# Transformer layer: prompt attention, paged decode attention and gated feed-forward

A Trainium2 kernel in raw Bass, and a series of changes to it. Each change is traced through the code, then its result is given.

The kernel runs one layer for a 1024-row prompt and eight single-row samples, with raw engine queues ordered only by counted semaphores. The prompt's attention goes through `PAIRS` head pairs, with scores, transposes and products passing between PE, ScalarE and DVE through `PSM` banks and two-slot buffers. The output projection, first norm and gated feed-forward follow, with operands split into high and low parts and multiplied as three products. The feed-forward loop of `NITER` = 7 trips also carries one sample's decode attention per trip: SP loads cache pages into the `KR` and `VR` rings, Pool multiplies keys, DVE reduces them, and PE applies `PR` to the values. The regions of `AR`, `ACC`, `WR` and `PSM` are reused across phases, so each overwrite relies on a wait that covers the last reader.

## The inputs

The reference program's inputs, by name, type and shape:

~~~text
x_prompt: float32 [1, 1024, 1024]
x_sample: float32 [8, 1, 1024]
cache_k: float32 [1, 320, 128, 8, 64]
cache_v: float32 [1, 320, 128, 8, 64]
cache_logf: float32 [1, 320, 128, 8]
state_pool: float32 [1, 8, 15, 512]
page_table: int32 [8, 32]
w_in: float32 [1, 1024, 2056]
b_f: float32 [1, 8]
w_pool: float32 [1, 4, 128, 128]
pool_scale: float32 [1, 512]
w_o: float32 [1, 1024, 1024]
ln1_g: float32 [1, 1024]
ln1_b: float32 [1, 1024]
w_gate: float32 [1, 1024, 2816]
w_up: float32 [1, 1024, 2816]
w_down: float32 [1, 2816, 1024]
ln2_g: float32 [1, 1024]
ln2_b: float32 [1, 1024]
~~~

## The kernel

This version passes the check below. Parts that the changes do not touch are left out, as marked.

~~~python
from contextlib import ExitStack
import numpy as np
import concourse.bass as bass
from concourse import mybir
F32 = mybir.dt.float32
F32R = mybir.dt.float32r
I32 = mybir.dt.int32
U32 = mybir.dt.uint32
ALU = mybir.AluOpType
ACT = mybir.ActivationFunctionType
AX = mybir.AxisListType
P = 128
D = 1024
KC = D // P
ROWS = 1024
RT = ROWS // P
NB = 8
H = 8
HD = 64
AW = H * HD
PAIRS = H // 2
STEPS = 2 * RT
GROUPS = 4
STATE = 15
NPAGE = 32
CH = 4
NCH = NPAGE // CH
POOL_PAGES = 320
DFF = 2816
FT = DFF // P
SCALE = HD ** -0.5
ALPHA = 2.0 ** 0.25
EPS = 1e-5
NEG = -1e30
HALF = 512
NWT = 3 * PAIRS + GROUPS
WS = 3
OC = 4
OCW = D // OC
NITER = (FT - 1) // 3
VALUES_AFTER = {1: (0,), 2: (1,), 3: (2,), 4: (3,), 5: (4,), 6: (5,), 7: (6, 7)}
class Chain:
    def __init__(self, eng, sem):
        self.eng, self.sem, self.n, self.base = eng, sem, 0, 0
    def __call__(self, ins):
        self.n += 1
        ins.then_inc(self.sem, 1)
        self.eng.wait_ge(self.sem, self.base + self.n)
    def iteration(self, i, per):
        self.before, self.per = self.n, per
        self.base, self.n = i * per + self.n, 0
    def after(self, times):
        assert self.n == self.per, (self.n, self.per)
        self.base, self.n = 0, self.before + self.per * times
def numbered(names):
    return {name: n for n, name in enumerate(names)}
def build(nc, t):
    ctx = ExitStack()
    with ctx:
        def sb(name, shape, dt=F32):
            return ctx.enter_context(nc.sbuf_tensor(name, shape, dt))
        def sem(name):
            return ctx.enter_context(nc.semaphore(name))
        XH = sb("XH", [P, KC, ROWS], F32R)
        XL = sb("XL", [P, KC, ROWS], F32R)
        WR = sb("WR", [P, WS, D])
        WH = sb("WH", [P, WS, D], F32R)
        WL = sb("WL", [P, WS, D], F32R)
        R2 = sb("R2", [P, 6, D], F32R)
        ACC = sb("ACC", [P, RT, D])
        AR = sb("AR", [P, 10 * D])
# ... lines 72 to 75 left out
        QB = sb("QB", [P, AW])
        SC = sb("SC", [P, NPAGE, H])
        PR = sb("PR", [P, NPAGE, H])
        GB = sb("GB", [P, NPAGE, H])
        PD = sb("PD", [P, 4, 32])
        PND = sb("PND", [P, 4, 32])
        PN = sb("PN", [P, H])
# ... lines 83 to 90 left out
        CS = sb("CS", [P, KC, NB])
        LNEW = sb("LNEW", [NB, NB, H])
# ... lines 93 to 109 left out
        PSM = ctx.enter_context(nc.psum_tensor("PSM", [P, 8, HALF], F32))
        negF_d = nc.dram_tensor("negF_d", (H, ROWS), F32).ap()
        q_d = nc.dram_tensor("q_d", (NB, AW), F32).ap()
        G_d = nc.dram_tensor("G_d", (NB, P, NPAGE * H), F32).ap()
        def pb(u):
            return PSM[:, 2 * (u % 2):2 * (u % 2) + 2, :].rearrange("p a n -> p (a n)")
        TB = PSM[:, 4:6, :].rearrange("p a n -> p (a n)")
        OB = PSM[:, 6, :]
# ... lines 118 to 123 left out
        L = [AR[:, n * D:(n + 1) * D] for n in (0, 1)]
        PT = [AR[:, n * D:(n + 1) * D] for n in (2, 3)]
        NF = [AR[:, n * D:(n + 1) * D] for n in (4, 5)]
        KST = AR[:, 6 * D:7 * D]
        VST = AR[:, 7 * D:8 * D]
        KN = AR[:, 8 * D:9 * D]
        VN = AR[:, 9 * D:10 * D]
        FRW = ROWS + NB
        fz, fa, fb, fnf = (AR[0:H, n * 1040:n * 1040 + FRW] for n in range(4))
        fone = AR[0:H, 4160:4160 + ROWS]
        LF, LS = ACC[:, 0:2, :], ACC[:, 2:4, :]
        GT = ACC[:, 4:6, :]
        scanmask = ACC[:, 6, :]
        cum = ACC[:, 7, 0:P]
        UW = ROWS + 16
        UB = [AR[:, n * UW:(n + 1) * UW] for n in range(3)]
        DB = AR[:, 3 * UW:3 * UW + ROWS]
        SN = AR[0:NB, 4160:4160 + NWT * P]
        at = 6 * D + 128
        UN = AR[0:STATE, at:at + AW]
        PROD = AR[0:NB, 7 * D:7 * D + AW]
        WP = AR[:, 7 * D + AW:8 * D].rearrange("p (g n) -> p g n", g=GROUPS)
        STT = AR[0:NB * STATE, 8 * D:8 * D + AW]
        RC = AR[:, 8 * D + 512:8 * D + 576].rearrange("p (g n) -> p g n", g=GROUPS)
        SEL = AR[0:NB * STATE, 8 * D + 576:8 * D + 608].rearrange("p (g n) -> p g n", g=GROUPS)
        SS = AR[:, 8 * D + 608:8 * D + 640].rearrange("p (g n) -> p g n", g=GROUPS)
        SD = AR[:, 8 * D + 640:8 * D + 672].rearrange("p (g n) -> p g n", g=GROUPS)
        SST = AR[:, 8 * D + 672:8 * D + 800].rearrange("p (j b) -> p j b", b=NB)
        KR = [AR[:, n * 2 * D:(n + 1) * 2 * D] for n in (0, 1)]
        VR = [AR[:, n * 2 * D:(n + 1) * 2 * D] for n in (2, 3)]
        LG, LB = AR[:, 8 * D:9 * D], AR[:, 9 * D:10 * D]
        GU = AR[:, 8 * D:9 * D]
        AM = AR[:, 9 * D:9 * D + AW]
        VS = AR[:, 9 * D + AW:10 * D]
        LG2, LB2 = WR[:, 0, :], WR[:, 1, :]
        TR = [AR[:, n * D:(n + 1) * D] for n in range(6)]
# ... lines 160 to 168 left out
        U = numbered(order)
# ... lines 170 to 173 left out
        T = numbered(torder)
# ... lines 175 to 177 left out
        O = numbered(oorder + ["sp", "sw"])
# ... lines 179 to 220 left out
        def _(sp):
            def pages(n, ring, slot, cache, done, used=None, count=None):
                numbers = [sp.value_load(page[0:1, bass.ds(n * CH + j, 1)], min_val=0, max_val=POOL_PAGES - 1)
                           for j in range(CH)]
                if used is not None:
                    sp.wait_ge(used, count)
                for j, p in enumerate(numbers):
                    sp.dma_start(ring[slot][:, j * AW:(j + 1) * AW],
                                 cache[bass.ds(p, 1), :, :].rearrange("a p n -> (a p) n")).then_inc(done[slot], 16)
            for dst, src in ((xs_raw, t["xsT"]), (wf_raw, t["wf"])):
                sp.dma_start(dst, src).then_inc(xswf_ld, 16)
            for e in range(KC + NWT):
# ... lines 233 to 236 left out
                if e == WS - 1:
                    for dst, src in ((bfc[:], t["bf"]), (scanmask, t["scanmask"]), (cum, t["cum"]),
                                     (ident[:], t["ident"]), (causal, t["causal"]), (psc[:], t["pscale"]),
                                     (page[:], t["page"]), (nmask, t["newmask"]), (blkmask[:], t["blkmask"])):
                        sp.dma_start(dst, src).then_inc(small_ld, 16)
                j = e - KC
                if j >= 2 and j % 3 == 2 and j // 3 < PAIRS:
# ... lines 244 to 256 left out
            for c in range(OC):
# ... lines 258 to 260 left out
                if c == 0:
# ... lines 262 to 265 left out
                    sp.wait_ge(vn_st, 16 * PAIRS)
                    sp.wait_ge(ob_free, O["sw"] + 1)
                    sp.dma_start(LG, t["ln1_g"].to_broadcast([P, D])).then_inc(ln1_ld, 16)
                    sp.dma_start(LB, t["ln1_b"].to_broadcast([P, D])).then_inc(ln1_ld, 16)
                    sp.dma_start(QB[:], q_d[0:1, :].to_broadcast([P, AW])).then_inc(qb_ld, 16)
                    sp.wait_ge(g_st, 16 * NB)
                    sp.wait_ge(small_ld, 16 * 9)
                    sp.wait_ge(cons_hi, 2)
                    sp.dma_start(GB[:].rearrange("p t h -> p (t h)"), G_d[0]).then_inc(gb_ld, 16)
                for n in (2 * c, 2 * c + 1):
                    if n >= 2:
                        pages(n, KR, n % 2, t["cache_k"], k_ld, k_red, n - 1)
                    else:
                        pages(n, KR, n % 2, t["cache_k"], k_ld)
            sp.wait_ge(k_mul, NCH)
            sp.dma_start(QB[:], q_d[1:2, :].to_broadcast([P, AW])).then_inc(qb_ld, 16)
            pages(0, VR, 0, t["cache_v"], v_ld)
            pages(1, VR, 1, t["cache_v"], v_ld)
            sp.wait_ge(wo_lo, OC)
            for s in range(WS):
                sp.dma_start(WR[:, s, :], t["ffn"][0, s]).then_inc(ffn_ld[s], 16)
            sp.wait_ge(m_max, 1)
            sp.dma_start(GB[:].rearrange("p t h -> p (t h)"), G_d[1]).then_inc(gb_ld, 16)
            sp.wait_ge(n1_b, RT)
            sp.wait_ge(vs_zero, 1)
            sp.dma_start(VS[0:NB, :], t["v_s"]).then_inc(vs_ld, 16)
# ... lines 292 to 294 left out
            def iteration(i, last):
                for k in range(9):
                    r, s = k // 3, k % 3
                    f = i * 3 + (1 + r)
                    nxt = f if s == 2 else f + 1
                    if not (last and r == 2 and s < 2):
                        sp.wait_ge(ffn_lo[s], nxt)
                        sp.dma_start(WR[:, s, :], t["ffn"][bass.ds(nxt, 1), s].rearrange("a p n -> (a p) n")
                                     ).then_inc(ffn_ld[s], 16)
                    if k < NCH:
                        n = i * NCH + (NCH + k)
                        pages(n, KR, k % 2, t["cache_k"], k_ld, k_red, n - 1)
                    for c in VALUES_AFTER.get(k, ()):
                        pages(i * NCH + (c + 2), VR, c % 2, t["cache_v"], v_ld, v_used, i * NCH + (c + 1))
                if not last:
                    sp.wait_ge(m_max, i + 2)
                    sp.dma_start(GB[:].rearrange("p t h -> p (t h)"),
                                 G_d[bass.ds(i + 2, 1)].rearrange("a p n -> (a p) n")).then_inc(gb_ld, 16)
                    sp.wait_ge(k_mul, i * NCH + 2 * NCH)
                    sp.dma_start(QB[:], q_d[bass.ds(i + 2, 1), :].to_broadcast([P, AW])).then_inc(qb_ld, 16)
            with sp.Fori(0, NITER - 1) as i:
                iteration(i, False)
            iteration(NITER - 1, True)
            for c in range(NCH - 2):
                pages(NITER * NCH + c + 2, VR, c % 2, t["cache_v"], v_ld, v_used, NITER * NCH + c + 1)
            for s in range(WS):
                sp.wait_ge(ffn_lo[s], FT)
            sp.dma_start(LG2, t["ln2_g"].to_broadcast([P, D])).then_inc(ln2_ld, 16)
            sp.dma_start(LB2, t["ln2_b"].to_broadcast([P, D])).then_inc(ln2_ld, 16)
            sp.wait_ge(v_used, NB * NCH)
            for k in range(KC):
                if k >= 6:
                    sp.wait_ge(t_used, k - 5)
                sp.dma_start(TR[k % 6], t["w_o"][k * P:(k + 1) * P, :]).then_inc(t_ld[k % 6], 16)
                if k == 5:
                    sp.wait_ge(hl_done, FT)
                    sp.wait_ge(am_full, NB)
                    for dst, src in ((xs1, t["xs"]), (sg, t["ln1_g"].to_broadcast([NB, D])),
                                     (sbeta, t["ln1_b"].to_broadcast([NB, D]))):
                        sp.dma_start(dst, src).then_inc(e_ld, 16)
            def tiles(i, first):
                for q, (r, s) in enumerate(((0, 0), (0, 1), (1, 0), (1, 1), (0, 2), (1, 2))):
                    used = (KC - 2 + q + 1 if q < 2 else q + 1) if first else i * 6 + (KC - 6 + q + 1)
                    sp.wait_ge(t_used, used)
                    sp.dma_start(TR[q], t["ffn"][bass.ds(i * 2 + r, 1), s].rearrange("a p n -> (a p) n")
                                 ).then_inc(t_ld[q], 16)
# ... lines 341 to 355 left out
        def _(pool):
# ... lines 357 to 367 left out
            pool.dma_start(negF_d, fnf[:, 0:ROWS]).then_inc(negF_st, 16)
            pool.wait_ge(ob_free, O["ft"] + 1)
            pool.dma_start(t["f_p"].rearrange("(i p) h -> p i h", p=P), f_rows[:, 0:RT, :]).then_inc(misc_st, 16)
            pool.dma_start(t["f_s"], f_rows[0:NB, RT, :]).then_inc(misc_st, 16)
# ... lines 372 to 404 left out
            def multiply(c, loaded, q_loaded):
                pool.wait_ge(k_ld[c % 2], loaded)
                if c == 0:
                    pool.wait_ge(qb_ld, q_loaded)
                keys = KR[c % 2].rearrange("p (j n) -> p j n", j=CH)
                pool.tensor_tensor(keys, keys, QB[:].rearrange("p (o n) -> p o n", o=1).to_broadcast([P, CH, AW]),
                                   ALU.mult).then_inc(k_mul, 1)
            def rest(s, n):
                pool.wait_ge(ffn_hi[s], n)
                pool.tensor_tensor(WL[:, s, :], WR[:, s, :], WH[:, s, :].bitcast(F32), ALU.subtract
                                   ).then_inc(ffn_lo[s], 1)
            for c in range(NCH):
                multiply(c, 64 * (c // 2 + 1), 16)
            for s in range(WS):
                rest(s, 1)
            for i in range(RT):
                pool.wait_ge(n1_g, i + 1)
                pool.tensor_tensor(ACC[:, i, :], ACC[:, i, :], LB, ALU.add).then_inc(n1_b, 1)
            pool.wait_ge(n1_b, RT)
            pool.memset(VS, 0.0).then_inc(vs_zero, 1)
            for s in range(2):
                rest(s, 2)
            def iteration(i, last):
                for k in range(9):
                    r, s = k // 3, k % 3
                    if k < NCH:
                        multiply(k, i * 256 + 64 * (4 + k // 2 + 1), i * 16 + 32)
                    if not (last and r == 2 and s < 2):
                        rest(s, i * 3 + (2 + r if s == 2 else 3 + r))
# ... lines 434 to 442 left out
                pool.dma_start(t["y_p"][i * P:(i + 1) * P, :], ACC[:, i, :]).then_inc(y_st, 16)
        @block.scalar
        def _(act):
            def entry_hi(e):
                act.wait_ge(raw_ld[e % WS], 16 * (e // WS + 1))
                j = e - KC
                if j >= WS:
                    act.wait_ge(pb_full, tile_use[j - WS] + 1)
                act.copy(XH[:, e, :] if j < 0 else WH[:, j % WS, :], WR[:, e % WS, :]).then_inc(ent_hi, 1)
            act.wait_ge(xswf_ld, 32)
            act.copy(xsH[:].rearrange("p k n -> p (k n)"), xs_raw).then_inc(small_hi, 1)
            act.copy(wfH[:].rearrange("p k n -> p (k n)"), wf_raw).then_inc(small_hi, 1)
            for e in range(KC + WS):
                entry_hi(e)
            act.wait_ge(small_ld, 16 * 9)
            act.copy(identR[:], ident[:]).then_inc(cons_hi, 1)
            act.copy(causalR[:], causal).then_inc(cons_hi, 1)
            act.wait_ge(f_z, 1)
            act.activation(fb, fa, ACT.Exp, scale=-1.0).then_inc(f_t, 1)
            act.wait_ge(f_u, 1)
            act.activation(fa, fnf, ACT.Ln).then_inc(f_l, 1)
            for p in range(PAIRS):
                uq, uk = U[("q", p)], U[("k", p)]
                ps = pb(uq)
# ... lines 467 to 487 left out
                for s in range(STEPS + 2):
# ... lines 489 to 495 left out
                    if 0 <= v < STEPS and v % 2:
                        w = (v % RT + 1) * P
                        act.wait_ge(tb_full, T[("t", p, v)] + 1)
                        if STEPS * p + v >= 2:
                            act.wait_ge(ob_full, O[("pv", p, v - 2)] + 1 if v >= 2 else O[("pv", p - 1, STEPS + v - 2)] + 1)
                        act.copy(PT[1][:, 0:w], TB[:, 0:w]).then_inc(tb_free, 1)
                act.wait_ge(tb_full, T[("ct", p)] + 1)
# ... lines 503 to 511 left out
            for c in range(OC):
# ... lines 513 to 515 left out
                src = WR[:, 0:2, :]
                act.copy((R2 if c % 2 else WH)[:, 0:2, :], src).then_inc(wo_hi, 1)
            def tile_hi(s, n, used, count):
                act.wait_ge(ffn_ld[s], n * 16)
                act.wait_ge(used, count)
                act.copy(WH[:, s, :], WR[:, s, :]).then_inc(ffn_hi[s], 1)
# ... lines 522 to 532 left out
                if i >= 3:
                    v = i - 3
                    act.wait_ge(tb_full, T[("x1", v)] + 1)
                    act.copy(XH[:, :, v * P:(v + 1) * P], TB.rearrange("p (k n) -> p k n", k=KC)).then_inc(x1_hi, 1)
                    act.mul(ACC[:, v, :], ACC[:, v, :], ALPHA).then_inc(n1_alpha, 1)
            def silu(f):
                act.wait_ge(g_full, f + 1)
                act.wait_ge(hl_done, f)
                act.activation(GU, PSM[:, 0:2, :].rearrange("p a n -> p (a n)"), ACT.Silu).then_inc(silu_done, 1)
            def hidden_hi(f, buf):
                act.wait_ge(gu_done, f + 1)
                act.copy(R2[:, 2 * buf, :], GU).then_inc(hh_done, 1)
            def exponentials(b):
                act.wait_ge(m_sub, b * 2 + 2)
                act.activation(PR[:], PR[:], ACT.Exp).then_inc(m_exp, 1)
                act.activation(PN[0:NB, :], lsub[:], ACT.Exp).then_inc(m_exp, 1)
            silu(0)
            tile_hi(0, 2, g_full, 1)
            hidden_hi(0, 0)
            tile_hi(1, 2, u_full, 1)
            def iteration(i, last):
                for r in range(3):
                    f = i * 3 + (1 + r)
                    silu(f)
                    if not (last and r == 2):
                        tile_hi(0, f + 2, g_full, f + 1)
                    if r == 0:
                        exponentials(i)
                    hidden_hi(f, (1 + r) % 3)
                    if not (last and r == 2):
                        tile_hi(1, f + 2, u_full, f + 1)
                    tile_hi(2, f + 1, d_full, f * 16)
            with act.Fori(0, NITER - 1) as i:
                iteration(i, False)
            iteration(NITER - 1, True)
            exponentials(NITER)
            for i in range(RT + 1):
                if i < RT:
# ... lines 571 to 573 left out
                    v = i - 1
                    act.wait_ge(n2_rs, v + 1)
                    act.activation(ACC[:, v, :], ACC[:, v, :], ACT.Identity, scale=rs[:, v, 0:1],
                                   bias=rs[:, v, 1:2]).then_inc(n2_y, 1)
            act.wait_ge(e_var, 1)
            act.activation(sd[0:NB, RT, 0:1], sd[0:NB, RT, 1:2], ACT.Sqrt).then_inc(e_sd, 1)
            def sample_silu(i):
                for r in range(2):
                    act.wait_ge(t_used, i * 6 + (KC + 2 * r + 2))
                    act.activation(hsilu[:, r, :], PSM[:, 4 + r, 0:NB], ACT.Silu).then_inc(e_silu, 1)
            with act.Fori(0, FT // 2) as i:
                sample_silu(i)
            act.wait_ge(e_var, 2)
            act.activation(sd[0:NB, RT, 0:1], sd[0:NB, RT, 1:2], ACT.Sqrt).then_inc(e_sd, 1)
        @block.tensor
        def _(pe):
            def claim(u):
                if u >= 2:
                    pe.wait_ge(pb_free, u - 1)
                return pb(u)
            def claim_tb(n):
                if n >= 1:
                    pe.wait_ge(tb_free, n)
                return TB
            def claim_ob(n):
                if n >= 1:
                    pe.wait_ge(ob_free, n)
                return OB
            PARTS = ((0, 0), (0, 1), (1, 0))
# ... lines 603 to 617 left out
            def turn(src, n=RT):
                for i in range(n):
                    ins = pe.transpose(TB[:, i * P:(i + 1) * P], src(i), ident[:])
                return ins
# ... lines 622 to 636 left out
            for p in range(PAIRS):
                project(3 * p, U[("q", p)])
                if p == 0:
                    pe.wait_ge(small_ld, 16 * 9)
                    pe.wait_ge(f_done, 1)
                    ob = claim_ob(O["ft"])
# ... lines 643 to 666 left out
                for s in range(STEPS + 2):
# ... lines 668 to 681 left out
                    if 0 <= v < STEPS:
                        claim_tb(T[("t", p, v)])
                        pe.wait_ge(e_done, STEPS * p + v + 1)
                        turn(lambda i: L[v % 2][:, i * P:(i + 1) * P], n=v % RT + 1).then_inc(tb_full, 1)
                    v = s - 2
# ... lines 687 to 695 left out
                claim_tb(T[("ct", p)])
                pe.wait_ge(ob_free, O[("pv", p, STEPS - 1)] + 1)
                turn(lambda i: KST[:, i * P:(i + 1) * P]).then_inc(tb_full, 1)
            def mixer(g):
                pe.wait_ge(d_done, g + 1)
                ps = claim(U[("w", g)])
                if g == 0:
                    pe.wait_ge(mix_ld, 16 * 4)
                for half in range(2):
                    hc = slice(half * HALF, (half + 1) * HALF)
                    ins = pe.matmul(ps[:, hc], WP[:, g, :], DB[:, hc], start=True, stop=True)
                ins.then_inc(pb_full, 1)
                claim_tb(T[("un", g)])
                pe.transpose(TB[0:STATE, 0:P], UB[0][:, UW - STATE:UW], ident[:]).then_inc(tb_full, 1)
# ... lines 710 to 729 left out
            for c in range(OC):
# ... lines 731 to 733 left out
                for i in range(RT + (3 if c == OC - 1 else 0)):
                    if i < RT:
                        ps = claim(U[("o", c, i)])
                        for k in range(KC):
                            if c == 0 and i == 0:
                                pe.wait_ge(cat_lo, k + 1)
                            for n, (a, b) in enumerate(PARTS):
                                ins = pe.matmul(ps[:, 0:OCW], (XH, XL)[a][:, k, i * P:(i + 1) * P], wo[b][:, k, :],
                                                start=(k == 0 and n == 0), stop=(k == KC - 1 and n == 2))
                        ins.then_inc(pb_full, 1)
                    if c == OC - 1 and i >= 3:
                        v = i - 3
                        claim_tb(T[("x1", v)])
                        pe.wait_ge(n1_b, v + 1)
                        turn(lambda k: ACC[:, v, k * P:(k + 1) * P]).then_inc(tb_full, 1)
            def product(s, bank, f, done):
                pe.wait_ge(ffn_lo[s], f + 1)
                out = PSM[:, bank:bank + 2, :].rearrange("p a n -> p (a n)")
                for k in range(KC):
                    for n, (a, b) in enumerate(PARTS):
                        for half in range(2):
                            hc = slice(half * HALF, (half + 1) * HALF)
                            ins = pe.matmul(out[:, hc], (WH, WL)[a][:, s, k * P:(k + 1) * P], (XH, XL)[b][:, k, hc],
                                            start=(k == 0 and n == 0), stop=(k == KC - 1 and n == 2))
                ins.then_inc(done, 1)
            def down(f, buf):
                pe.wait_ge(ffn_lo[2], f + 1)
                pe.wait_ge(hl_done, f + 1)
                for n in range(2 * RT):
                    i, half = n // 2, n % 2
                    pe.wait_ge(d_free, f * 16 + (n + 1))
                    for m, (a, b) in enumerate(PARTS):
                        ins = pe.matmul(PSM[:, 4 + n % 2, :], R2[:, 2 * buf + a, i * P:(i + 1) * P],
                                        (WH, WL)[b][:, 2, half * HALF:(half + 1) * HALF],
                                        start=(m == 0), stop=(m == 2))
                    ins.then_inc(d_full, 1)
            def maximum(b):
                pe.wait_ge(m_max, b + 1)
                pe.transpose(PSM[0:H, 6, 0:P], mxp[:], ident[:]).then_inc(m_t, 1)
            def spread_maximum(b):
                pe.wait_ge(m_dg, b + 1)
                pe.matmul(PSM[:, 7, 0:H], ones[0:H, :], dg[:], start=True, stop=True).then_inc(m_b, 1)
            def denominator(b):
                pe.wait_ge(m_sum, b * 2 + 2)
                pe.matmul(PSM[:, 7, 16:17], PD[:].rearrange("p a n -> p (a n)"), ones[:, 0:1], start=True, stop=False)
                pe.matmul(PSM[:, 7, 16:17], PND[:].rearrange("p a n -> p (a n)"), ones[:, 0:1],
                          start=False, stop=True).then_inc(den_full, 1)
            def values(c, loaded):
                pe.wait_ge(v_ld[c % 2], loaded)
                last = c == NCH - 1
                if last:
                    pe.matmul(PSM[0:H, 6, :], PN[:], VS, start=False, stop=False, skip_group_check=True)
                for j in range(CH):
                    ins = pe.matmul(PSM[32 * j:32 * j + H, 6, :], PR[:, c * CH + j, :], VR[c % 2][:, j * AW:(j + 1) * AW],
                                    start=(c == 0), stop=last, skip_group_check=True)
                ins.then_inc(v_used, 1)
            def to_columns(b):
                pe.wait_ge(am_done, b + 1)
                pe.wait_ge(den_inv, b + 1)
                for c in range(AW // P):
                    ins = pe.matmul(PSM[:, 7, 32 + c:33 + c], AM[:, c * P:(c + 1) * P], ones[:, 0:1], start=True, stop=True)
                ins.then_inc(am_full, 1)
            pe.wait_ge(consts, 4)
            claim_ob(O["sw"] + 1)
# ... lines 798 to 805 left out
            def iteration(i, last):
                for k in range(9):
                    r, s = k // 3, k % 3
                    f = i * 3 + (1 + r)
                    if s == 0:
                        pe.wait_ge(silu_done, f)
                        product(0, 0, f, g_full)
                    elif s == 1:
                        pe.wait_ge(gu_done, f)
                        product(1, 2, f, u_full)
                    else:
                        down(f - 1, r)
                    if k == 0:
                        spread_maximum(i)
                    if k == 1:
                        denominator(i)
                        pe.wait_ge(vs_ld, 16)
                    for c in VALUES_AFTER.get(k, ()):
                        values(c, i * 256 + 64 * (c // 2 + 1))
                to_columns(i)
                maximum(i + 1)
# ... lines 827 to 834 left out
            to_columns(NITER)
            pe.wait_ge(am_cs, NB)
            pe.wait_ge(gu_done, FT)
            mix = PSM[0:NB, 0:2, :].rearrange("p a n -> p (a n)")
# ... lines 839 to 873 left out
        def _(dve):
            link = Chain(dve, dve_chain)
            def entry_lo(e):
                dve.wait_ge(ent_hi, e + 1)
                j = e - KC
                hi = XH[:, e, :] if j < 0 else WH[:, j % WS, :]
                dve.tensor_tensor(XL[:, e, :] if j < 0 else WL[:, j % WS, :], WR[:, e % WS, :], hi.bitcast(F32),
                                  ALU.subtract).then_inc(ent_lo, 1)
# ... lines 882 to 913 left out
            for p in range(PAIRS):
# ... lines 915 to 920 left out
                if p == 0:
                    dve.wait_ge(ob_full, O["ft"] + 1)
                    link(dve.tensor_copy(f_rows[:, 0:RT, :].rearrange("p i h -> p (i h)"), OB[:, 0:RT * H]))
                    dve.tensor_copy(f_rows[0:NB, RT, :], OB[0:NB, RT * H:(RT + 1) * H]).then_inc(ob_free, 1)
                ps = pb(U[("k", p)])
                for hh in range(2):
# ... lines 927 to 932 left out
                if p == 0:
                    dve.wait_ge(ob_full, O["c"] + 1)
                    for m in range(2):
                        ls = LS[:, m, :].rearrange("p (h k) -> p h k", h=H)
                        tot = OB[:, m * H:(m + 1) * H].rearrange("p (h o) -> p h o", o=1).to_broadcast([P, H, P])
                        ins = dve.tensor_tensor(ls, tot, ls, ALU.subtract)
                    ins.then_inc(ob_free, 1)
                entry_lo(KC + WS + 3 * p)
                dve.wait_ge(pb_full, U[("v", p)] + 1)
# ... lines 942 to 953 left out
                for s in range(STEPS + 2):
                    if s < STEPS:
# ... lines 956 to 960 left out
                        if STEPS * p + s >= 2:
                            dve.wait_ge(tb_full, T[("t", p, s - 2) if s >= 2 else ("t", p - 1, STEPS + s - 2)] + 1)
                        dve.tensor_tensor_reduce(L[s % 2][:, 0:w], pb(u)[:, 0:w], NF[hh][:, 0:w], -SCALE, 3e38,
                                                 ALU.add, ALU.min, negm[:, s % 2:s % 2 + 1]).then_inc(pb_free, 1)
                    v = s - 1
                    if 0 <= v < STEPS:
                        if v % 2 == 0:
                            w = (v % RT + 1) * P
                            dve.wait_ge(tb_full, T[("t", p, v)] + 1)
                            if STEPS * p + v >= 2:
                                dve.wait_ge(ob_full, O[("pv", p, v - 2) if v >= 2 else ("pv", p - 1, STEPS + v - 2)] + 1)
                            dve.tensor_copy(PT[0][:, 0:w], TB[:, 0:w]).then_inc(tb_free, 1)
                        dve.wait_ge(e_done, STEPS * p + v + 1)
                        if STEPS * p + v >= 2:
                            dve.wait_ge(ob_free, O[("pv", p, v - 2) if v >= 2 else ("pv", p - 1, STEPS + v - 2)] + 1)
                        dve.reciprocal(rinv[:, v % 2:v % 2 + 1], rsum[:, v % 2:v % 2 + 1]).then_inc(inv_done, 1)
                    v = s - 2
                    if v >= 0:
                        hh, i = v // RT, v % RT
                        dve.wait_ge(ob_full, O[("pv", p, v)] + 1)
                        dve.wait_ge(inv_done, STEPS * p + v + 1)
                        dve.tensor_scalar(KST[:, i * P + hh * HD:i * P + hh * HD + HD], OB[:, 0:HD],
                                          rinv[:, v % 2:v % 2 + 1], None, ALU.mult).then_inc(ob_free, 1)
            entry_lo(KC + NWT - 1)
            def finish_group(g):
                dve.wait_ge(pb_full, U[("w", g)] + 1)
                if g == 0:
                    dve.wait_ge(g_st, 16 * NB)
                dve.tensor_scalar(ACC[:, GROUPS + g, :], pb(U[("w", g)]), psc[:, g:g + 1], None, ALU.mult
                                  ).then_inc(pb_free, 1)
                dve.wait_ge(tb_full, T[("un", g)] + 1)
                dve.tensor_copy(UN[:, g * P:(g + 1) * P], TB[0:STATE, 0:P]).then_inc(tb_free, 1)
# ... lines 993 to 1022 left out
            dve.tensor_tensor(SS, OB[:, 0:GROUPS * NB].rearrange("p (g b) -> p g b", g=GROUPS), us, ALU.add
                              ).then_inc(ob_free, 1)
            dve.wait_ge(ob_free, O["sp"] + 1)
            for g in range(GROUPS):
                ins = dve.scalar_tensor_tensor(out=SD[:, g, :], in0=SS[:, g, :], scalar=0.5 ** (g + 1), in1=us[:, g, :],
# ... lines 1028 to 1030 left out
            for g in range(GROUPS):
                ins = dve.tensor_scalar(CS[:, GROUPS + g, :], OB[:, g * NB:(g + 1) * NB], psc[:, g:g + 1], None, ALU.mult)
            ins.then_inc(ob_free, 1)
            dve.wait_ge(pb_free, U[("sn", 1)] + 1)
            qkv = SN[:, 0:3 * PAIRS * P].rearrange("b (p c n) -> b c p n", p=PAIRS, c=3)
# ... lines 1036 to 1044 left out
            def output_lo(c):
                dve.wait_ge(wo_hi, c + 1)
                hi, lo = (R2[:, 0:2, :], R2[:, 2:4, :]) if c % 2 else (WH[:, 0:2, :], WL[:, 0:2, :])
                dve.tensor_tensor(lo, WR[:, 0:2, :], hi.bitcast(F32), ALU.subtract).then_inc(wo_lo, 1)
            def output(c, i):
                u = U[("o", c, i)]
                dve.wait_ge(pb_full, u + 1)
                cols = ACC[:, i, c * OCW:(c + 1) * OCW]
                dve.scalar_tensor_tensor(out=cols, in0=cols, scalar=ALPHA, in1=pb(u)[:, 0:OCW],
                                         op0=ALU.mult, op1=ALU.add).then_inc(pb_free, 1)
            def reduce_keys(c, multiplied):
                dve.wait_ge(k_mul, multiplied)
                dve.tensor_reduce(SC[:, c * CH:(c + 1) * CH, :].rearrange("p j h -> p (j h)"),
                                  KR[c % 2].rearrange("p (a n) -> p a n", n=HD), AX.X, ALU.add).then_inc(k_red, 1)
            def statistics(i, rows, src, done):
                for half in range(2):
                    ins = dve.bn_stats(st[0:rows, half, :], src[:, half * HALF:(half + 1) * HALF])
                link(ins)
                link(dve.bn_aggr(mv[0:rows, i, :], st[0:rows, :, :].rearrange("p a n -> p (a n)")))
                dve.tensor_scalar(sd[0:rows, i, 1:2], mv[0:rows, i, 1:2], EPS, None, ALU.add).then_inc(done, 1)
            def inverse(i, rows, done):
                link(dve.reciprocal(rs[0:rows, i, 0:1], sd[0:rows, i, 0:1]))
                dve.scalar_tensor_tensor(out=rs[0:rows, i, 1:2], in0=mv[0:rows, i, 0:1], scalar=-1.0,
                                         in1=rs[0:rows, i, 0:1], op0=ALU.mult, op1=ALU.mult).then_inc(done, 1)
# ... lines 1069 to 1079 left out
            for s in range(RT + 3):
                if s < RT:
                    output(OC - 1, s)
                    dve.wait_ge(pb_free, U[("o", OC - 1, s)] + 1)
                    statistics(s, P, ACC[:, s, :], n1_var)
                if 1 <= s <= RT:
# ... lines 1086 to 1102 left out
            def row_maximum(b):
                dve.wait_ge(k_red, b * NCH + NCH)
                dve.wait_ge(gb_ld, b * 16 + 16)
                link(dve.scalar_tensor_tensor(out=SC[:], in0=SC[:], scalar=SCALE, in1=GB[:], op0=ALU.mult, op1=ALU.add))
                link(dve.tensor_reduce(mxp[:], SC[:].rearrange("p t h -> p h t"), AX.X, ALU.max))
                dve.tensor_tensor(mxp[0:NB, :], mxp[0:NB, :], LNEW[:, bass.ds(b, 1), :].rearrange("p o h -> p (o h)"),
                                  ALU.max).then_inc(m_max, 1)
            def head_maximum(b):
                dve.wait_ge(m_t, b + 1)
                link(dve.tensor_reduce(gm[:], PSM[0:H, 6, 0:P], AX.X, ALU.max))
                dve.tensor_scalar(dg[:], ident[0:H, 0:H], gm[:], None, ALU.mult).then_inc(m_dg, 1)
            def subtract_maximum(b):
                dve.wait_ge(m_b, b + 1)
                link(dve.tensor_copy(Mb[:], PSM[:, 7, 0:H]))
                dve.tensor_tensor(PR[:], SC[:], Mb[:].rearrange("p (o h) -> p o h", o=1).to_broadcast([P, NPAGE, H]),
                                  ALU.subtract).then_inc(m_sub, 1)
                dve.tensor_tensor(lsub[:], LNEW[:, bass.ds(b, 1), :].rearrange("p o h -> p (o h)"), Mb[0:NB, :],
                                  ALU.subtract).then_inc(m_sub, 1)
            def sum_probabilities(b):
                dve.wait_ge(m_exp, b * 2 + 2)
                link(dve.tensor_reduce(psum_row[:], PR[:].rearrange("p t h -> p h t"), AX.X, ALU.add))
                for dst, src, rows in ((PD, psum_row, P), (PND, PN, NB)):
                    dve.tensor_copy(dst[0:rows, :, 0:H], src[0:rows, :].rearrange("p (o h) -> p o h", o=1
                                    ).to_broadcast([rows, 4, H])).then_inc(m_sum, 1)
            def invert_denominator(b):
                dve.wait_ge(den_full, b + 1)
                dve.reciprocal(rden[:], PSM[:, 7, 16:17]).then_inc(den_inv, 1)
            def own_heads(b):
                dve.wait_ge(v_used, b * NCH + NCH)
                dve.wait_ge(den_inv, b + 1)
                dve.scalar_tensor_tensor(out=AM.rearrange("p (h n) -> p h n", h=H),
                                         in0=PSM[:, 6, :].rearrange("p (h n) -> p h n", h=H), scalar=rden[:],
                                         in1=blkmask[:].rearrange("p (h o) -> p h o", o=1).to_broadcast([P, H, HD]),
                                         op0=ALU.mult, op1=ALU.mult).then_inc(am_done, 1)
            def keep_columns(b):
                dve.wait_ge(am_full, b + 1)
                dve.tensor_copy(CS[:, 0:AW // P, bass.ds(b, 1)].rearrange("p k o -> p (k o)"), PSM[:, 7, 32:32 + AW // P]
                                ).then_inc(am_cs, 1)
            def gate_times_up(f):
                dve.wait_ge(silu_done, f + 1)
                dve.wait_ge(u_full, f + 1)
                dve.tensor_tensor(GU, GU, PSM[:, 2:4, :].rearrange("p a n -> p (a n)"), ALU.mult).then_inc(gu_done, 1)
            def hidden_lo(f, buf):
                dve.wait_ge(hh_done, f + 1)
                dve.tensor_tensor(R2[:, 2 * buf + 1, :], GU, R2[:, 2 * buf, :].bitcast(F32), ALU.subtract
                                  ).then_inc(hl_done, 1)
            def add_down(f):
                dve.wait_ge(d_free, f * 16 + 2)
                for n in range(2 * RT):
                    i, half = n // 2, n % 2
                    cols = ACC[:, i, half * HALF:(half + 1) * HALF]
                    dve.wait_ge(d_full, f * 16 + (n + 1))
                    dve.tensor_tensor(cols, cols, PSM[:, 4 + n % 2, :], ALU.add).then_inc(d_free, 1)
            row_maximum(0)
# ... lines 1157 to 1163 left out
            def iteration(i, last):
                for k in range(9):
                    r, s = k // 3, k % 3
                    f = i * 3 + (1 + r)
                    if k == 0:
                        subtract_maximum(i)
                    elif k == 1:
                        sum_probabilities(i)
                    elif k == 2:
                        invert_denominator(i)
                    if s == 1:
                        gate_times_up(f)
                    if s == 2:
                        hidden_lo(f, (1 + r) % 3)
                        if k == 8:
                            row_maximum(i + 1)
                            own_heads(i)
                        add_down(f - 1)
                    if k == 0:
                        dve.wait_ge(m_sub, i * 2 + 2)
                    if k < NCH:
                        reduce_keys(k, i * NCH + (NCH + k + 1))
                keep_columns(i)
                head_maximum(i + 1)
            LINKS = 5
            with dve.Fori(0, NITER - 1) as i:
                link.iteration(i, LINKS)
                iteration(i, False)
            link.after(NITER - 1)
# ... lines 1193 to 1212 left out
            def sample_norm(residual, out, n, vectors, done, product):
                link(dve.scalar_tensor_tensor(out=xs2, in0=residual, scalar=ALPHA, in1=product,
                                              op0=ALU.mult, op1=ALU.add))
                statistics(RT, NB, xs2, e_var)
                dve.wait_ge(e_sd, n)
                inverse(RT, NB, e_rs)
                dve.wait_ge(e_rs, n)
                link(dve.tensor_scalar(xs2, xs2, rs[0:NB, RT, 0:1], rs[0:NB, RT, 1:2], ALU.mult, ALU.add))
                dve.wait_ge(*vectors)
                link(dve.tensor_tensor(xs2, xs2, sg, ALU.mult))
                dve.tensor_tensor(out, xs2, sbeta, ALU.add).then_inc(done, 1)
# ... lines 1224 to 1229 left out
            with dve.Fori(0, FT // 2) as i:
                for r in range(2):
                    dve.wait_ge(e_silu, i * 2 + (r + 1))
                    if r == 0:
                        dve.wait_ge(t_used, i * 6 + KC)
                    dve.tensor_tensor(hid[:, r, :], hsilu[:, r, :], PSM[:, 4 + r, NB:2 * NB], ALU.mult).then_inc(e_hid, 1)
            dve.wait_ge(t_used, KC + 3 * FT)
            sample_norm(xs1, xs2, 2, (e_vec_ld, 32), e_y, mix)
def kernel(x_prompt, x_sample, cache_k, cache_v, cache_logf, state_pool, page_table, w_in, b_f, w_pool, pool_scale,
# ... lines 1239 to 1241 left out
    def chunked(a):
        return a.reshape(KC, P, -1).transpose(1, 0, 2)
    def tiles(a, width):
        c = chunked(a)
        return c.reshape(P, KC, -1, width).transpose(2, 0, 1, 3).reshape(-1, P, KC * width)
# ... lines 1247 to 1290 left out
    t = {name: nc.dram_tensor(name, a.shape, mybir.dt.from_np(a.dtype), kind="ExternalInput").ap()
         for name, a in arrays.items()}
    for name, shape in outs.items():
        t[name] = nc.dram_tensor(name, shape, F32, kind="ExternalOutput").ap()
# ... lines 1295 to 1302 left out
~~~

## The check

Each version is built for the chip and then run in the instruction-level simulator with its race detector on. The run must end, and the outputs must be finite and agree with the reference within bounds. A version can fail by a data race (a PSUM bank conflict among them), a semaphore race, a deadlock, NaN or inf, wrong values, a read of memory that it has not written, or a refusal by the build. The simulator fills memory that was never written with NaN and refuses most reads of bytes that still belong to an earlier tile.

## Change 1, to the kernel above

~~~diff
--- before.py
+++ after.py
@@ -420,7 +420,6 @@
             for i in range(RT):
                 pool.wait_ge(n1_g, i + 1)
                 pool.tensor_tensor(ACC[:, i, :], ACC[:, i, :], LB, ALU.add).then_inc(n1_b, 1)
-            pool.wait_ge(n1_b, RT)
             pool.memset(VS, 0.0).then_inc(vs_zero, 1)
             for s in range(2):
                 rest(s, 2)
@@ -539,8 +538,10 @@
                 act.wait_ge(g_full, f + 1)
                 act.wait_ge(hl_done, f)
                 act.activation(GU, PSM[:, 0:2, :].rearrange("p a n -> p (a n)"), ACT.Silu).then_inc(silu_done, 1)
-            def hidden_hi(f, buf):
+            def hidden_hi(f, buf, d_used):
                 act.wait_ge(gu_done, f + 1)
+                if d_used is not None:
+                    act.wait_ge(d_full, d_used)
                 act.copy(R2[:, 2 * buf, :], GU).then_inc(hh_done, 1)
             def exponentials(b):
                 act.wait_ge(m_sub, b * 2 + 2)
@@ -548,7 +549,7 @@
                 act.activation(PN[0:NB, :], lsub[:], ACT.Exp).then_inc(m_exp, 1)
             silu(0)
             tile_hi(0, 2, g_full, 1)
-            hidden_hi(0, 0)
+            hidden_hi(0, 0, None)
             tile_hi(1, 2, u_full, 1)
             def iteration(i, last):
                 for r in range(3):
@@ -558,7 +559,7 @@
                         tile_hi(0, f + 2, g_full, f + 1)
                     if r == 0:
                         exponentials(i)
-                    hidden_hi(f, (1 + r) % 3)
+                    hidden_hi(f, (1 + r) % 3, i * 48 + 16 * max(r - 1, 0))
                     if not (last and r == 2):
                         tile_hi(1, f + 2, u_full, f + 1)
                     tile_hi(2, f + 1, d_full, f * 16)
@@ -580,6 +581,8 @@
             def sample_silu(i):
                 for r in range(2):
                     act.wait_ge(t_used, i * 6 + (KC + 2 * r + 2))
+                    if r == 0:
+                        act.wait_ge(e_hid, i * 2)
                     act.activation(hsilu[:, r, :], PSM[:, 4 + r, 0:NB], ACT.Silu).then_inc(e_silu, 1)
             with act.Fori(0, FT // 2) as i:
                 sample_silu(i)
@@ -741,7 +744,7 @@
                                 ins = pe.matmul(ps[:, 0:OCW], (XH, XL)[a][:, k, i * P:(i + 1) * P], wo[b][:, k, :],
                                                 start=(k == 0 and n == 0), stop=(k == KC - 1 and n == 2))
                         ins.then_inc(pb_full, 1)
-                    if c == OC - 1 and i >= 3:
+                    if i >= 3:
                         v = i - 3
                         claim_tb(T[("x1", v)])
                         pe.wait_ge(n1_b, v + 1)
@@ -772,6 +775,7 @@
                 pe.transpose(PSM[0:H, 6, 0:P], mxp[:], ident[:]).then_inc(m_t, 1)
             def spread_maximum(b):
                 pe.wait_ge(m_dg, b + 1)
+                pe.wait_ge(am_cs, b)
                 pe.matmul(PSM[:, 7, 0:H], ones[0:H, :], dg[:], start=True, stop=True).then_inc(m_b, 1)
             def denominator(b):
                 pe.wait_ge(m_sum, b * 2 + 2)
@@ -971,8 +975,6 @@
                                 dve.wait_ge(ob_full, O[("pv", p, v - 2) if v >= 2 else ("pv", p - 1, STEPS + v - 2)] + 1)
                             dve.tensor_copy(PT[0][:, 0:w], TB[:, 0:w]).then_inc(tb_free, 1)
                         dve.wait_ge(e_done, STEPS * p + v + 1)
-                        if STEPS * p + v >= 2:
-                            dve.wait_ge(ob_free, O[("pv", p, v - 2) if v >= 2 else ("pv", p - 1, STEPS + v - 2)] + 1)
                         dve.reciprocal(rinv[:, v % 2:v % 2 + 1], rsum[:, v % 2:v % 2 + 1]).then_inc(inv_done, 1)
                     v = s - 2
                     if v >= 0:
@@ -1113,6 +1115,7 @@
                 dve.tensor_scalar(dg[:], ident[0:H, 0:H], gm[:], None, ALU.mult).then_inc(m_dg, 1)
             def subtract_maximum(b):
                 dve.wait_ge(m_b, b + 1)
+                dve.wait_ge(v_used, b * NCH)
                 link(dve.tensor_copy(Mb[:], PSM[:, 7, 0:H]))
                 dve.tensor_tensor(PR[:], SC[:], Mb[:].rearrange("p (o h) -> p o h", o=1).to_broadcast([P, NPAGE, H]),
                                   ALU.subtract).then_inc(m_sub, 1)
@@ -1130,6 +1133,7 @@
             def own_heads(b):
                 dve.wait_ge(v_used, b * NCH + NCH)
                 dve.wait_ge(den_inv, b + 1)
+                dve.wait_ge(am_full, b)
                 dve.scalar_tensor_tensor(out=AM.rearrange("p (h n) -> p h n", h=H),
                                          in0=PSM[:, 6, :].rearrange("p (h n) -> p h n", h=H), scalar=rden[:],
                                          in1=blkmask[:].rearrange("p (h o) -> p h o", o=1).to_broadcast([P, H, HD]),
@@ -1179,8 +1183,6 @@
                             row_maximum(i + 1)
                             own_heads(i)
                         add_down(f - 1)
-                    if k == 0:
-                        dve.wait_ge(m_sub, i * 2 + 2)
                     if k < NCH:
                         reduce_keys(k, i * NCH + (NCH + k + 1))
                 keep_columns(i)
~~~

This adds waits on `d_full`, `e_hid`, `am_cs`, `v_used` and `am_full`, drops Pool's `n1_b` wait and DVE's `ob_free` and `m_sub` waits, and issues the `x1` transposes under `i >= 3` for every `c`. Two things are to be checked: whether each `x1` transpose's `n1_b` count can arrive where PE waits, and whether the `VS` memset follows all reads of `LB`.

At `c = 0` the loop over `i` reaches `i = 3`, where PE waits for `n1_b` at 1. Pool raises `n1_b` when it adds `LB` to a normalised row of `ACC`, and `statistics` takes a row only after `output(OC - 1, s)`, which needs products that PE issues in the pass `c = 3`. PE cannot get there: one fault. `VS` is the upper half of `LB`, and the memset follows eight additions with no wait: another.

Both lie behind the loop over `PAIRS`, where DVE breaks first. At `p = 0`, `s = 2`, the `tensor_scalar` for `v = 0` reads `rinv[:, 0:1]`; at `s = 3` the `reciprocal` for `v = 2` writes that column. The reader raises only `ob_free`, whose wait is gone. The printed waits left are `tb_full`, `e_done` at 3, and `ob_full` at the count that the reader itself waited for. None follows the read, so this is a data race on `rinv`. On a chip, VectorE's strict FIFO with two operations in between would keep the read first; the detector asks for a semaphore.

Verdict: it fails with a data race.

Result: the version failed with a data race.

~~~text
RaceCondition: Single-core race (core 0)
WRITE(rinv) without proper synchronization with prior op READ(rinv) which is DVE instruction #56, but this WRITE is only synchronized with DVE instructions through #54.
Prior Instruction I-9824 : DVE TensorScalarPtr wait:S[inv_done]>=1 out=[dt.float32@AR_set+6144:[[10240, 128], [1, 64]]] in=[dt.float32@PSM_set+3072:[[4096, 128], [1, 64]], dt.float32@rinv_set:[[2, 128], [1, 1]]] op0=AluOpType.mult reverse0=False op1=AluOpType.bypass reverse1=False apply_transpose=False is_tensor_scalar_addr=False is_scalar_tensor_tensor=False is_tensor_tensor_scan=False negate_second_output=False  update:S[ob_free]++1
Current Instruction I-9832 : DVE Reciprocal wait:S[e_done]>=3 out=[dt.float32@rinv_set:[[2, 128], [1, 1]]] in=[dt.float32@rsum_set:[[2, 128], [1, 1]]]  update:S[inv_done]++1
~~~

## Change 2, to the kernel above

~~~diff
--- before.py
+++ after.py
@@ -539,8 +539,10 @@
                 act.wait_ge(g_full, f + 1)
                 act.wait_ge(hl_done, f)
                 act.activation(GU, PSM[:, 0:2, :].rearrange("p a n -> p (a n)"), ACT.Silu).then_inc(silu_done, 1)
-            def hidden_hi(f, buf):
+            def hidden_hi(f, buf, d_used):
                 act.wait_ge(gu_done, f + 1)
+                if d_used is not None:
+                    act.wait_ge(d_full, d_used)
                 act.copy(R2[:, 2 * buf, :], GU).then_inc(hh_done, 1)
             def exponentials(b):
                 act.wait_ge(m_sub, b * 2 + 2)
@@ -548,7 +550,7 @@
                 act.activation(PN[0:NB, :], lsub[:], ACT.Exp).then_inc(m_exp, 1)
             silu(0)
             tile_hi(0, 2, g_full, 1)
-            hidden_hi(0, 0)
+            hidden_hi(0, 0, None)
             tile_hi(1, 2, u_full, 1)
             def iteration(i, last):
                 for r in range(3):
@@ -558,7 +560,7 @@
                         tile_hi(0, f + 2, g_full, f + 1)
                     if r == 0:
                         exponentials(i)
-                    hidden_hi(f, (1 + r) % 3)
+                    hidden_hi(f, (1 + r) % 3, i * 48 + 16 * max(r - 1, 0))
                     if not (last and r == 2):
                         tile_hi(1, f + 2, u_full, f + 1)
                     tile_hi(2, f + 1, d_full, f * 16)
@@ -580,6 +582,8 @@
             def sample_silu(i):
                 for r in range(2):
                     act.wait_ge(t_used, i * 6 + (KC + 2 * r + 2))
+                    if r == 0:
+                        act.wait_ge(e_hid, i * 2)
                     act.activation(hsilu[:, r, :], PSM[:, 4 + r, 0:NB], ACT.Silu).then_inc(e_silu, 1)
             with act.Fori(0, FT // 2) as i:
                 sample_silu(i)
@@ -772,6 +776,7 @@
                 pe.transpose(PSM[0:H, 6, 0:P], mxp[:], ident[:]).then_inc(m_t, 1)
             def spread_maximum(b):
                 pe.wait_ge(m_dg, b + 1)
+                pe.wait_ge(am_cs, b)
                 pe.matmul(PSM[:, 7, 0:H], ones[0:H, :], dg[:], start=True, stop=True).then_inc(m_b, 1)
             def denominator(b):
                 pe.wait_ge(m_sum, b * 2 + 2)
@@ -1113,6 +1118,7 @@
                 dve.tensor_scalar(dg[:], ident[0:H, 0:H], gm[:], None, ALU.mult).then_inc(m_dg, 1)
             def subtract_maximum(b):
                 dve.wait_ge(m_b, b + 1)
+                dve.wait_ge(v_used, b * NCH)
                 link(dve.tensor_copy(Mb[:], PSM[:, 7, 0:H]))
                 dve.tensor_tensor(PR[:], SC[:], Mb[:].rearrange("p (o h) -> p o h", o=1).to_broadcast([P, NPAGE, H]),
                                   ALU.subtract).then_inc(m_sub, 1)
~~~

This adds waits on `d_full` in `hidden_hi`, `e_hid` in `sample_silu`, `am_cs` in `spread_maximum` and `v_used` in `subtract_maximum`. Two things are to be checked: whether `d_full` can reach `i * 48 + 16 * max(r - 1, 0)` without needing the `R2` copy held behind it, and whether `e_hid` can reach `i * 2` before `sample_silu` writes `hsilu` again.

`hidden_hi` with f = 3i + 1 + r overwrites a plane of `R2` that, from f = 3 on, was last read by `down(f - 3, buf)`. Each `down` raises `d_full` by 16, so that reader ends at 48i + 16(r - 1). The new counts are 48i, 48i and 48i + 16, never lower. PE issues `down(3i - 1)` in step 8 of trip i - 1 (for i > 0; at i = 0 the count 48i is 0) and `down(3i)` in step 2 of trip i, each ahead of the `product(1, 2, f, u_full)` that `gu_done` at f + 1 depends on. The Trainium skill's TensorE page has matmuls complete in program order, so the counts stand once `gu_done` passes, and no later copy is needed.

DVE raises `e_hid` twice a trip, with the operations that read `hsilu`; 2i covers trips through i - 1. Those need `e_silu` up to 2i, from ScalarE's earlier trips, and `t_used` at 6i + 2, below the 6i + 10 just passed.

`keep_columns(b - 1)` precedes `head_maximum(b)` on DVE, and sample b - 1's `values` precede `spread_maximum(b)` on PE, so `am_cs` and `v_used` arrive too.

Verdict: it passes the check.

Result: the version passed the check.

## Change 3, on top of change 2

~~~diff
--- before.py
+++ after.py
@@ -776,7 +776,6 @@
                 pe.transpose(PSM[0:H, 6, 0:P], mxp[:], ident[:]).then_inc(m_t, 1)
             def spread_maximum(b):
                 pe.wait_ge(m_dg, b + 1)
-                pe.wait_ge(am_cs, b)
                 pe.matmul(PSM[:, 7, 0:H], ones[0:H, :], dg[:], start=True, stop=True).then_inc(m_b, 1)
             def denominator(b):
                 pe.wait_ge(m_sum, b * 2 + 2)
@@ -1136,6 +1135,7 @@
             def own_heads(b):
                 dve.wait_ge(v_used, b * NCH + NCH)
                 dve.wait_ge(den_inv, b + 1)
+                dve.wait_ge(am_full, b)
                 dve.scalar_tensor_tensor(out=AM.rearrange("p (h n) -> p h n", h=H),
                                          in0=PSM[:, 6, :].rearrange("p (h n) -> p h n", h=H), scalar=rden[:],
                                          in1=blkmask[:].rearrange("p (h o) -> p h o", o=1).to_broadcast([P, H, HD]),
~~~

This removes the `am_cs` wait from `spread_maximum` and adds an `am_full` wait at count `b` to `own_heads`. Two things are to be checked: whether `m_dg` at `b + 1` orders the read of `PSM` bank 7 in `keep_columns` before the matmul of `spread_maximum`, and whether `am_full` can reach `b` before `own_heads(b)` must run.

`keep_columns(b - 1)` copies `PSM[:, 7, 32:32 + AW // P]`, and the matmul of `spread_maximum(b)` writes `PSM[:, 7, 0:H]`. Columns 32 to 35 and 0 to 7 are disjoint, so only the bank is shared. A DVE trip ends with `keep_columns(i)` and then `head_maximum(i + 1)`. The copy therefore stands ahead of a `tensor_reduce`, whose completion `link` awaits, and of the `tensor_scalar` that raises `m_dg` to b + 1. VectorE's queue is a strict FIFO, so the copy's read has ended when `m_dg` lets PE write the bank.

`own_heads(b)` writes `AM`, which `to_columns(b - 1)` reads; that call raises `am_full` once, to b. It needs `am_done` and `den_inv` at b, which DVE raised for sample b - 1, and PE issues it at the end of trip b - 1. DVE's own `keep_columns(b - 1)` waits for `am_full` at b before trip b begins, while `own_heads(b)` comes in step 8 of trip b. The added wait finds its count already there, and at b = 0 it asks for 0.

Verdict: it passes the check.

Result: the version passed the check.

## Change 4, on top of change 3

~~~diff
--- before.py
+++ after.py
@@ -303,9 +303,11 @@
                                      ).then_inc(ffn_ld[s], 16)
                     if k < NCH:
                         n = i * NCH + (NCH + k)
-                        pages(n, KR, k % 2, t["cache_k"], k_ld, k_red, n - 1)
+                        sp.wait_ge(k_red, n - 1)
+                        pages(n, KR, k % 2, t["cache_k"], k_ld)
                     for c in VALUES_AFTER.get(k, ()):
-                        pages(i * NCH + (c + 2), VR, c % 2, t["cache_v"], v_ld, v_used, i * NCH + (c + 1))
+                        sp.wait_ge(v_used, i * NCH + (c + 1))
+                        pages(i * NCH + (c + 2), VR, c % 2, t["cache_v"], v_ld)
                 if not last:
                     sp.wait_ge(m_max, i + 2)
                     sp.dma_start(GB[:].rearrange("p t h -> p (t h)"),
@@ -316,7 +318,8 @@
                 iteration(i, False)
             iteration(NITER - 1, True)
             for c in range(NCH - 2):
-                pages(NITER * NCH + c + 2, VR, c % 2, t["cache_v"], v_ld, v_used, NITER * NCH + c + 1)
+                sp.wait_ge(v_used, NITER * NCH + c + 1)
+                pages(NITER * NCH + c + 2, VR, c % 2, t["cache_v"], v_ld)
             for s in range(WS):
                 sp.wait_ge(ffn_lo[s], FT)
             sp.dma_start(LG2, t["ln2_g"].to_broadcast([P, D])).then_inc(ln2_ld, 16)
@@ -776,6 +779,7 @@
                 pe.transpose(PSM[0:H, 6, 0:P], mxp[:], ident[:]).then_inc(m_t, 1)
             def spread_maximum(b):
                 pe.wait_ge(m_dg, b + 1)
+                pe.wait_ge(am_cs, b)
                 pe.matmul(PSM[:, 7, 0:H], ones[0:H, :], dg[:], start=True, stop=True).then_inc(m_b, 1)
             def denominator(b):
                 pe.wait_ge(m_sum, b * 2 + 2)
~~~

This moves SP's `k_red` and `v_used` waits out of `pages`, ahead of its page-number loads, in the loop and for `v_used` after it, and adds an `am_cs` wait to `spread_maximum`. Two things are to be checked: whether the moved waits still cover the last reads of each `KR` and `VR` slot, and whether `am_cs` can reach `b` before `spread_maximum(b)`.

In `pages` the wait stood between four `value_load` calls and four `dma_start` calls; it now stands ahead of both, still in front of the transfers on SP. The loads read `page`, which no ring transfer writes, and wait for no semaphore. Key chunk n = 8i + 8 + k goes to slot k % 2, last held by chunk n - 2, whose `reduce_keys` raises `k_red` to n - 1. Value chunk 8i + c + 2 goes to slot c % 2, last held by chunk 8i + c, whose `values` raises `v_used` to 8i + c + 1. After the loop 8i becomes 56. Those are the counts waited for, and SP meets its waits and transfers in unchanged order, so the slots are covered.

`keep_columns(b - 1)` raises `am_cs` to b. It needs `am_full` at b from `to_columns(b - 1)`, which PE issues at the end of trip b - 1, ahead of `spread_maximum(b)`. On DVE it also precedes `head_maximum(b)`, which raises the `m_dg` that PE waits for first. The new wait closes no circle.

Verdict: it passes the check.

Result: the version passed the check.

## Change 5, on top of change 3

~~~diff
--- before.py
+++ after.py
@@ -303,9 +303,11 @@
                                      ).then_inc(ffn_ld[s], 16)
                     if k < NCH:
                         n = i * NCH + (NCH + k)
-                        pages(n, KR, k % 2, t["cache_k"], k_ld, k_red, n - 1)
+                        sp.wait_ge(k_red, n - 1)
+                        pages(n, KR, k % 2, t["cache_k"], k_ld)
                     for c in VALUES_AFTER.get(k, ()):
-                        pages(i * NCH + (c + 2), VR, c % 2, t["cache_v"], v_ld, v_used, i * NCH + (c + 1))
+                        sp.wait_ge(v_used, i * NCH + (c + 1))
+                        pages(i * NCH + (c + 2), VR, c % 2, t["cache_v"], v_ld)
                 if not last:
                     sp.wait_ge(m_max, i + 2)
                     sp.dma_start(GB[:].rearrange("p t h -> p (t h)"),
@@ -316,7 +318,8 @@
                 iteration(i, False)
             iteration(NITER - 1, True)
             for c in range(NCH - 2):
-                pages(NITER * NCH + c + 2, VR, c % 2, t["cache_v"], v_ld, v_used, NITER * NCH + c + 1)
+                sp.wait_ge(v_used, NITER * NCH + c + 1)
+                pages(NITER * NCH + c + 2, VR, c % 2, t["cache_v"], v_ld)
             for s in range(WS):
                 sp.wait_ge(ffn_lo[s], FT)
             sp.dma_start(LG2, t["ln2_g"].to_broadcast([P, D])).then_inc(ln2_ld, 16)
@@ -420,7 +423,6 @@
             for i in range(RT):
                 pool.wait_ge(n1_g, i + 1)
                 pool.tensor_tensor(ACC[:, i, :], ACC[:, i, :], LB, ALU.add).then_inc(n1_b, 1)
-            pool.wait_ge(n1_b, RT)
             pool.memset(VS, 0.0).then_inc(vs_zero, 1)
             for s in range(2):
                 rest(s, 2)
@@ -776,6 +778,7 @@
                 pe.transpose(PSM[0:H, 6, 0:P], mxp[:], ident[:]).then_inc(m_t, 1)
             def spread_maximum(b):
                 pe.wait_ge(m_dg, b + 1)
+                pe.wait_ge(am_cs, b)
                 pe.matmul(PSM[:, 7, 0:H], ones[0:H, :], dg[:], start=True, stop=True).then_inc(m_b, 1)
             def denominator(b):
                 pe.wait_ge(m_sum, b * 2 + 2)
~~~

This moves SP's `k_red` and `v_used` waits ahead of the page-number loads, removes Pool's `n1_b` wait before the `VS` memset, and adds an `am_cs` wait to `spread_maximum`. Two things are to be checked: whether the moved waits still cover the last reads of each `KR` and `VR` slot, and whether Pool's additions finish reading `LB` before the memset writes `VS`.

Each moved wait still stands in front of its four `dma_start` calls; only the `value_load` calls, which read `page`, now follow it. Key chunk n replaces chunk n - 2, whose `reduce_keys` raises `k_red` to n - 1, the count waited for. Value chunk 8i + c + 2 replaces chunk 8i + c, whose `values` raises `v_used` to 8i + c + 1, again the count. The rings are covered.

`LB` is `AR[:, 9 * D:10 * D]` and `VS` is `AR[:, 9 * D + AW:10 * D]`, the upper half of the same columns. Pool reads `LB` in eight additions and then writes `VS`. The last wait in front of the memset is `n1_g` at 8, which passes before the addition for `i = 7` starts, so it says nothing about the end of that read. That addition raises `n1_b` to 8 when it ends, and Pool no longer waits for it: a data race between the last addition and the memset. By the Trainium skill's GPSIMD page each core finishes its share of 16 partitions before its next instruction, so a chip would not be harmed; the detector asks for a semaphore.

Verdict: it fails with a data race.

Result: the version failed with a data race.

~~~text
RaceCondition: Single-core race (core 0)
WRITE(AR) without proper synchronization with prior op READ(AR) which is Pool instruction #69, but this WRITE is only synchronized with Pool instructions through #67.
Prior Instruction I-3597 :  PL TensorTensor wait:S[n1_g]>=8 out=[dt.float32@ACC_set+7168:[[8192, 128], [1, 1024]]] in=[dt.float32@ACC_set+7168:[[8192, 128], [1, 1024]], dt.float32@AR_set+9216:[[10240, 128], [1, 1024]]] op=AluOpType.add  update:S[n1_b]++1
Current Instruction I-3598 :  PL Memset out=[dt.float32@AR_set+9728:[[10240, 128], [1, 512]]] mode=Const constant=0  update:S[vs_zero]++1
~~~
